# A change to a kernel

A Trainium2 kernel in Tile for eight cores. Each change is traced through the code before it is run; then its result is given, and at the end why.

## The inputs

From the reference program:

~~~python
D_MODEL = 1024
BATCH = 1
SEQ = 512
DEPTH = 2
CHUNK = 64
Q_BLOCK = 128
MIX_WIDTH = D_MODEL
FOX_HEADS = 8
FOX_HEAD_DIM = 64
FOX_WIDTH = FOX_HEADS * FOX_HEAD_DIM
RET_HEADS = 4
RET_HEAD_DIM = 128
RET_WIDTH = RET_HEADS * RET_HEAD_DIM
IN_WIDTH = 3 * FOX_WIDTH + FOX_HEADS + 4 * RET_WIDTH
ROPE_BASE = 10000.0
N_GROUPS = 4
EXPERTS_PER_GROUP = 8
N_EXPERTS = N_GROUPS * EXPERTS_PER_GROUP
TOP_K_INNER = 2
D_EXPERT = D_MODEL // 2
DISPATCH_BLOCK = 128
RMS_EPS = 1e-6
kernel_name = 'hybrid_fox_retnet_hmoe_trunk'
_drawn_inputs = setup_float32
def setup_float32(seed: int = 0) -> dict:
    key = jax.random.key(0)
    ks = jax.random.split(key, 14)
    f32 = jnp.float32
    def nrm(k, shape, scale):
        return jax.random.normal(k, shape, f32) * scale
    return {
        'x': nrm(ks[0], (BATCH, SEQ, D_MODEL), 1.0),
        'norm_mix_w': 1.0 + nrm(ks[1], (DEPTH, D_MODEL), 0.1),
        'w_in': nrm(ks[2], (DEPTH, D_MODEL, IN_WIDTH), D_MODEL ** -0.5),
        'fox_forget_b': jax.random.uniform(ks[3], (DEPTH, FOX_HEADS), f32, 1.0, 3.0),
        'w_out': nrm(ks[4], (DEPTH, MIX_WIDTH, D_MODEL), MIX_WIDTH ** -0.5),
        'norm_ffn_w': 1.0 + nrm(ks[5], (DEPTH, D_MODEL), 0.1),
        'w_router_group': nrm(ks[6], (DEPTH, D_MODEL, N_GROUPS), D_MODEL ** -0.5),
        'b_router_group': nrm(ks[7], (DEPTH, N_GROUPS), 0.01),
        'w_router_expert': nrm(ks[8], (DEPTH, D_MODEL, N_EXPERTS), D_MODEL ** -0.5),
        'b_router_expert': nrm(ks[9], (DEPTH, N_EXPERTS), 0.01),
        'w_expert_gate': nrm(ks[10], (DEPTH, N_EXPERTS, D_MODEL, D_EXPERT), D_MODEL ** -0.5),
        'w_expert_up': nrm(ks[11], (DEPTH, N_EXPERTS, D_MODEL, D_EXPERT), D_MODEL ** -0.5),
        'w_expert_down': nrm(ks[12], (DEPTH, N_EXPERTS, D_EXPERT, D_MODEL), D_EXPERT ** -0.5),
        'norm_final_w': 1.0 + nrm(ks[13], (D_MODEL,), 0.1),
    }
def setup_float32(seed=0):
    import zlib
    import numpy as np
    out = dict(_drawn_inputs(seed))
    spreads = {}
    factors = {'b_router_group': 3.272}
    for name, (base, spread) in spreads.items():
        noise = np.random.default_rng([zlib.crc32(name.encode()), seed]).standard_normal(out[name].shape)
        drawn = base * np.exp(spread * noise) if base else spread * noise
        out[name] = __import__('jax').numpy.asarray(drawn.astype(out[name].dtype))
    for name, factor in factors.items():
        out[name] = (out[name] * factor).astype(out[name].dtype)
    return out
def setup_inputs():
    return {k: jnp.asarray(v).astype(jnp.bfloat16) for k, v in setup_float32(0).items()}
~~~

## The kernel

This version passes the check below.

~~~python
import numpy as np
import ml_dtypes
from concourse import mybir
import concourse.bass as bass
F32, BF, HF, U32 = mybir.dt.float32, mybir.dt.bfloat16, mybir.dt.float16, mybir.dt.uint32
ACT, ALU, AX = mybir.ActivationFunctionType, mybir.AluOpType, mybir.AxisListType
G8 = [list(range(8))]
EPS = 1e-6
NEG = -1e30
CAP = 56
def input_shard_spec():
    return {}
def _consts():
    P = 128
    p = np.arange(P)
    cols = {}
    cols["ident"] = np.eye(P)
    cols["m2"] = (p[:, None] % 64 == p[None, :] % 64) / 1024.0
    e = np.zeros((P, P))
    e[0, :64] = 1
    e[1, 64:] = 1
    cols["esel"] = e
    cols["iota"] = np.tile(np.arange(64), (P, 1))
    cols["ublk"] = (p[None, :] >= p[:, None]) * 0.125
    tri = np.zeros((P, P))
    for d in range(2):
        tri[:64, d * 64:(d + 1) * 64] = (np.arange(64)[:, None] < np.arange(64)[None, :])
    cols["tri"] = tri
    r = np.ones((P, 32))
    r[:, ::8] = 0
    cols["reset"] = r
    inv = 1.0 / (10000.0 ** (np.arange(64) / 64.0))
    ang = inv[:, None] * np.arange(512)[None, :]
    tab = np.stack([np.concatenate([np.cos(ang), np.cos(ang)], 0), np.concatenate([-np.sin(ang), np.sin(ang)], 0)], 1)
    off, o, arrs = {}, 0, []
    for k, v in cols.items():
        off[k] = (o, v.shape[1])
        o += v.shape[1]
        arrs.append(v)
    ch = np.concatenate(arrs, 1).astype(np.float16)
    cb = np.concatenate([np.eye(P), np.where(p[None, :] > p[:, None], NEG, 0.0)], 1).astype(np.float32).astype(ml_dtypes.bfloat16)
    D = np.zeros((4, P, 512))
    for h in range(4):
        lg = np.log(1.0 - 2.0 ** (-5.0 - h))
        l, j = p[:, None], np.arange(512)[None, :]
        ok = (l // 64 == j // 64) | (l < j)
        D[h] = np.where(ok, np.exp(lg * np.abs(j - l)), 0.0) * 128.0 ** -0.5
    return off, ch, cb, D.astype(np.float16), tab.astype(np.float16)
def kernel(tc, ins, outs):
    nc = tc.nc
    out = outs[0]
    off, ch_np, cb_np, d_np, tab_np = _consts()
    ch_d = nc.inline_tensor(ch_np, name="ch_np")
    tab_d = nc.inline_tensor(tab_np, name="tab_np")
    cb_d, d_d = nc.inline_tensor(cb_np, name="cb_np"), nc.inline_tensor(d_np, name="d_np")
    pid = nc.sync.partition_id()
    pidg = nc.gpsimd.partition_id()
    import contextlib
    st = contextlib.ExitStack()
    with st:
        cp = st.enter_context(tc.sbuf_pool(name="cp", bufs=1))
        wp = st.enter_context(tc.sbuf_pool(name="wp", bufs=1))
        ep = st.enter_context(tc.sbuf_pool(name="ep", bufs=4))
        sp_ = st.enter_context(tc.sbuf_pool(name="sp", bufs=1))
        s1p = st.enter_context(tc.sbuf_pool(name="s1p", bufs=1))
        s2 = st.enter_context(tc.sbuf_pool(name="s2", bufs=2))
        pp = st.enter_context(tc.psum_pool(name="pp", bufs=8))
        def ps(dt=F32, shape=(128, 512)):
            return pp.tile(list(shape), dt, name="ps", tag="ps")
        def bc(ap, axis, n):
            a = ap.unsqueeze(axis)
            shp = list(a.shape)
            shp[axis] = n
            return a.to_broadcast(shp)
        SYNC = mybir.DependencyInfo(mybir.DependencyClass.Sync, mybir.DependencyReason.DATA)
        def after(ins_, gate):
            if gate is not None:
                tc.add_manual_dep(ins_.ins, gate.ins.name, SYNC, reason="window")
            return ins_
        nc.scalar.preload_act_table_set("natural_log_exp_and_others")
        xob = cp.tile([128, 512], BF, name="xob")
        for h in range(2):
            nc.sync.dma_start(out=xob[h * 64:h * 64 + 64],
                              in_=ins["x"][0][bass.ds(pid * 64, 64), h * 512:(h + 1) * 512])
        ch = cp.tile([128, ch_np.shape[1]], HF, name="ch")
        nc.scalar.dma_start(out=ch[:], in_=ch_d[:, :])
        wrow = sp_.tile([2, 5, 512], BF, name="wrow", tag="b8a")
        nc.scalar.dma_start(out=wrow[:, 0:2], in_=ins["norm_mix_w"].rearrange("l (h f) -> h l f", h=2))
        nc.gpsimd.dma_start(out=wrow[:, 2:4], in_=ins["norm_ffn_w"].rearrange("l (h f) -> h l f", h=2))
        nc.gpsimd.dma_start(out=wrow[:, 4], in_=ins["norm_final_w"].rearrange("(h f) -> h f", h=2))
        WROW = {("mix", 0): 0, ("mix", 1): 1, ("ffn", 0): 2, ("ffn", 1): 3, "final": 4}
        C = {k: ch[:, o:o + n] for k, (o, n) in off.items()}
        Dt = cp.tile([128, 512], HF, name="Dt")
        tab = cp.tile([128, 2, 512], HF, name="tab")
        cb = cp.tile([128, 256], BF, name="cb")
        fbb = cp.tile([128, 2], BF, name="fbb")
        wn = cp.tile([128, 5, 512], BF, name="wn")
        wr = cp.tile([128, 2, 8, 40], BF, name="wr")
        br = cp.tile([1, 2, 40], BF, name="br")
        epsf = cp.tile([128, 1], F32, name="epsf")
        nc.gpsimd.memset(epsf[:], EPS)
        onef = cp.tile([128, 1], F32, name="onef")
        nc.gpsimd.memset(onef[:], 1.0)
        for l in range(2):
            nc.gpsimd.dma_start(out=fbb[:, l:l + 1],
                                in_=ins["fox_forget_b"][l:l + 1, bass.ds(pidg, 1)].to_broadcast([128, 1]))
        m2 = cp.tile([128, 128], F32, name="m2")
        nc.vector.tensor_copy(out=m2[:], in_=C["m2"])
        id32 = cp.tile([128, 128], F32, name="id32")
        ub32 = cp.tile([128, 128], F32, name="ub32")
        on32 = cp.tile([128, 128], F32, name="on32")
        ones = cp.tile([128, 128], HF, name="ones")
        fbf = cp.tile([128, 2], F32, name="fbf")
        qaug = cp.tile([128, 512], HF, name="qaug")
        kaug = cp.tile([128, 512], HF, name="kaug")
        spz = cp.tile([128, 2, 4], F32, name="spz")
        hl = cp.tile([128, 4, 64], HF, name="hl")
        iota4 = cp.tile([128, 64, 4], HF, name="iota4")
        aTs = [cp.tile([128, 4, 64], HF, name="aT%d" % g) for g in range(4)]
        def setup_later():
            nc.gpsimd.tensor_copy(out=id32[:], in_=C["ident"])
            nc.gpsimd.tensor_copy(out=ub32[:], in_=C["ublk"])
            nc.gpsimd.memset(on32[:], 0.125)
            nc.gpsimd.memset(ones[:], 1.0)
            nc.gpsimd.tensor_copy(out=fbf[:], in_=fbb[:])
            nc.gpsimd.memset(qaug[64:128], 8.0)
            nc.gpsimd.memset(kaug[64:128], 0.0)
            nc.gpsimd.memset(hl[:], 0.0)
            nc.gpsimd.tensor_copy(out=iota4[:], in_=bc(C["iota"], 2, 4))
            for g in range(4):
                nc.gpsimd.memset(aTs[g][:, :, CAP:64], 0.0)
            nc.gpsimd.memset(wr[:], 0.0)
            nc.gpsimd.memset(br[:], NEG)
        W = {}
        Q = []
        def q_win(l):
            w = ins["w_in"][l].rearrange("(k p) c -> p k c", p=128)
            od = pid % 2
            hh = pid // 2
            pieces = [(640, pid + 1536, 1), (384, pid * 64 + 1024, 64), (448, pid * 64 + 2568, 64),
                      (512, hh * 128 + (1 - od) * 64 + 2568, 64), (576, pid * 64 + 3080, 64),
                      (256, pid * 64, 64), (320, pid * 64 + 512, 64),
                      (0, hh * 128 + 1544, 128), (128, hh * 128 + 2056, 128)]
            def go(c, o, n):
                if c == 640:
                    W["win", l] = wp.tile([128, 8, 648], BF, name="win")
                return nc.sync.dma_start(out=W["win", l][:, :, c:c + n], in_=w[:, :, bass.ds(o, n)])
            for c, o, n in pieces:
                Q.append(lambda c=c, o=o, n=n: go(c, o, n))
        def q_wout(l):
            def go(s, v):
                if s == 0 and v == 0:
                    W["wout", l] = wp.tile([128, 8, 1024], BF, name="wout")
                return nc.sync.dma_start(out=W["wout", l][64 * s:64 * s + 64, 4 * v:4 * v + 4],
                                         in_=ins["w_out"][l][s * 512 + 256 * v:s * 512 + 256 * v + 256].rearrange("(r p) c -> p r c", p=64))
            def rows(s):
                if s == 0:
                    W["wout", l] = wp.tile([128, 8, 1024], BF, name="wout")
                return nc.sync.dma_start(out=W["wout", l][64 * s:64 * s + 64, 0], in_=ins["w_out"][l][bass.ds(pid * 64 + 512 * s, 64)])
            for s in range(2):
                if l == 0:
                    Q.append(lambda s=s: rows(s))
                else:
                    for v in range(2):
                        Q.append(lambda s=s, v=v: go(s, v))
        def q_exp(l, g, nm):
            K, N = (4, 1024) if nm == "w_expert_down" else (8, 512)
            def go(hf):
                if hf == 0:
                    W[nm, l, g] = ep.tile([128, K, N], BF, name=nm)
                src = ins[nm][l, bass.ds(pid + 8 * g, 1)].rearrange("e (p k) f -> p (e k) f" if nm == "w_expert_down" else "e (k p) f -> p (e k) f", p=128)
                if nm == "w_expert_down":
                    part = lambda ap: ap.rearrange("p k (h c f) -> p (k h) c f", h=2, c=2)[:, :, hf]
                else:
                    part = lambda ap: ap[:, hf * K // 2:(hf + 1) * K // 2]
                return nc.sync.dma_start(out=part(W[nm, l, g][:]), in_=part(src))
            return [lambda hf=hf: go(hf) for hf in range(2)]
        def q_experts(l):
            for g in range(4):
                Q.extend(q_exp(l, g, "w_expert_gate") + q_exp(l, g, "w_expert_up"))
            wd = [q_exp(l, g, "w_expert_down") for g in range(4)]
            Q.extend([wd[g][c] for c in range(2) for g in range(4)])
        def pump(n, gate=None):
            for _ in range(min(n, len(Q))):
                after(Q.pop(0)(), gate)
        def load_rest(gate):
            after(nc.sync.dma_start(out=tab[:], in_=tab_d[:, :, :]), gate)
            nc.sync.dma_start(out=cb[:], in_=cb_d[:, :])
            nc.sync.dma_start(out=Dt[:], in_=d_d[bass.ds(pid // 2, 1)].rearrange("a p f -> (a p) f"))
        def load_router(l, eng, gate):
            after(eng.dma_start(out=wr[:, l, :, 0:4], in_=ins["w_router_group"][l].rearrange("(k p) c -> p k c", p=128)), gate)
            eng.dma_start(out=wr[:, l, :, 8:40], in_=ins["w_router_expert"][l].rearrange("(k p) c -> p k c", p=128))
            if l == 0:
                eng.dma_start(out=br[:, :, 0:4], in_=ins["b_router_group"].rearrange("(a l) c -> a l c", a=1))
                eng.dma_start(out=br[:, :, 8:40], in_=ins["b_router_expert"].rearrange("(a l) c -> a l c", a=1))
        def warm(n):
            p = ps()
            return [nc.tensor.matmul(p[:], lhsT=C["ident"], rhs=bc(C["ident"], 1, 4), start=True, stop=True) for _ in range(n)]
        def rsqrt(o, i):
            t = s2.tile([128, 4], F32, name="rq")[:, 0:i.shape[1]]
            nc.scalar.activation(t, i, ACT.Ln, bias=epsf[:])
            nc.scalar.activation(o, t, ACT.Exp, scale=-0.5)
        def exchange(dsts, srcs, before=None, **kw):
            with tc.collective(replica_groups=G8, shared_outs=dsts, sems=len(dsts)) as cc:
                if before is not None:
                    before()
                incs = [cc.remote_dma_broadcast_einops(d, s, remote_sem=m, **kw) for d, s, m in zip(dsts, srcs, cc.sems)]
                for d, m, i in zip(dsts, cc.sems, incs):
                    cc.wait_inc(m, i, acquire=[d])
        def ag(dsts, srcs, pat):
            exchange(dsts, srcs, repeat=pat)
        def a2a(dsts, srcs, before=None):
            exchange(dsts, srcs, before, rearrange="R P S F -> S P R F")
        def resid(x):
            ph = [ps(F32, (128, 256)) for _ in range(2)]
            for c in range(2):
                nc.tensor.matmul(ph[c][:], lhsT=id32[:], rhs=x[:, 256 * c:256 * c + 256], start=True, stop=False, skip_group_check=True)
            return ph
        def normed(src, key, dt, name, early=0):
            jk = s1p.tile([128, 512], HF, name="jk", tag="t1")
            ssq = s1p.tile([128, 2], F32, name="ssq")
            xw = s2.tile([128, 512], F32, name="xw", tag="sw2")
            pm = ps(F32, (128, 1))
            if key == ("mix", 0):
                wn_row(0)
            for c in range(2):
                sl = slice(256 * c, 256 * c + 256)
                nc.scalar.activation(jk[:, sl], src[c][:], ACT.Square, accum_out=ssq[:, c:c + 1])
                gx = nc.vector.tensor_mul(out=xw[:, sl], in0=src[c][:], in1=wn[:, WROW[key], sl])
                if c == 0:
                    pump(early, gx)
                nc.tensor.matmul(pm[:], lhsT=m2[:], rhs=ssq[:, c:c + 1], start=(c == 0), stop=(c == 1))
            if key != "final" and key != ("mix", 0):
                warm(3)
            r = s1p.tile([128, 1], F32, name="rs")
            rsqrt(r[:], pm[:])
            hh = s1p.tile([128, 512], dt, name=name, tag="hh")
            g = nc.vector.tensor_scalar_mul(out=hh[:, 0:256], in0=xw[:, 0:256], scalar1=r[:])
            nc.scalar.activation(hh[:, 256:512], xw[:, 256:512], ACT.Copy, scale=r[:])
            return hh, g
        def keep(src):
            x = s2.tile([128, 512], F32, name="x")
            for c in range(2):
                nc.vector.tensor_copy(out=x[:, 256 * c:256 * c + 256], in_=src[c][:])
            return x
        def transposed(hh, dst):
            for a in range(2):
                pt = ps(HF, (128, 2, 2, 64))
                for j in range(2):
                    nc.tensor.transpose(pt[:, j].rearrange("p h t -> p (h t)"), hh[:, 256 * a + 128 * j:256 * a + 128 * j + 128], C["ident"])
                v = dst[:, a].rearrange("p (h j) t -> p j h t", h=2)
                if a == 0:
                    nc.vector.tensor_copy(out=v, in_=pt[:])
                else:
                    g = nc.scalar.copy(out=v, in_=pt[:])
            return g
        KF = [4 * h + 2 * a + j for a in range(2) for h in range(2) for j in range(2)]
        def mixer(l, src, x, bud):
            hh, gn = normed(src, ("mix", l), HF, "hh", bud[4])
            if x is None:
                x = keep(src)
            hTl = s1p.tile([128, 2, 4, 64], HF, name="hTl", tag="hl")
            g0 = transposed(hh, hTl[:])
            hT = sp_.tile([128, 8, 512], HF, name="hT", tag="b8c")
            ag([hT[:, 4 * a:4 * a + 4].rearrange("p k (r t) -> p k r t", r=8) for a in range(2)],
               [hTl[:, a] for a in range(2)], "R p k t -> S p k R t")
            if l == 0:
                pump(2, g0)
                load_rest(g0)
                load_router(0, nc.scalar, g0)
            if l == 0:
                for j in range(1, 5):
                    wn_row(j)
                pump(bud[0], g0)
                warm(bud[1])
            else:
                pump(bud[0], warm(bud[1])[4])
            win = W["win", l]
            fg = s1p.tile([128, 4, 65], F32, name="fg")
            vt = s1p.tile([128, 4, 192], HF, name="vt")
            pv = [ps() for _ in range(4)]
            for a in range(2):
                for i in range(4):
                    for k in range(4 * a, 4 * a + 4):
                        nc.tensor.matmul(pv[i][:, 0:257], lhsT=hT[:, k, 128 * i:128 * i + 128], rhs=win[:, KF[k], 384:641],
                                         start=(k == 0), stop=(k == 7))
                    if a == 1:
                        nc.vector.tensor_copy(out=fg[:, i], in_=pv[i][:, 192:257])
                        nc.scalar.copy(out=vt[:, i], in_=pv[i][:, 0:192])
            f = fg[:, :, 64]
            az = s1p.tile([128, 4], F32, name="az")
            mz = s1p.tile([128, 4], F32, name="mz")
            nc.scalar.activation(az[:], f, ACT.Abs, bias=fbf[:, l:l + 1])
            nc.vector.tensor_scalar(out=mz[:], in0=f, scalar1=fbf[:, l:l + 1], scalar2=0.0, op0=ALU.add, op1=ALU.min)
            ea = s1p.tile([128, 4], F32, name="ea")
            nc.scalar.activation(ea[:], az[:], ACT.Exp, scale=-1.0)
            la = s1p.tile([128, 4], F32, name="la")
            nc.scalar.activation(la[:], ea[:], ACT.Ln, bias=onef[:])
            nc.vector.tensor_sub(out=spz[:, 0], in0=la[:], in1=mz[:])
            spi = s1p.tile([128, 4], F32, name="spi")
            nc.vector.tensor_tensor_scan(out=spi[:], data0=ones[:, 0:4], data1=spz[:, 0], initial=0.0, op0=ALU.mult, op1=ALU.add)
            nc.vector.tensor_sub(out=spz[:, 1], in0=spi[:], in1=spz[:, 0])
            def proj(c, mid=None):
                ph = [ps(F32, (128, 256)) for _ in range(2)]
                for v in range(2):
                    if v == 1 and mid is not None:
                        mid()
                    for k in range(8):
                        nc.tensor.matmul(ph[v][:], lhsT=win[:, KF[k], c:c + 128], rhs=hT[:, k, 256 * v:256 * v + 256], start=(k == 0), stop=(k == 7))
                return ph
            tt = sp_.tile([128, 4, 512], HF, name="tt", tag="XT")
            def rotary(ph, i):
                sw = s2.tile([128, 512], F32, name="sw2")
                for v in range(2):
                    sl = slice(256 * v, 256 * v + 256)
                    nc.scalar.copy(out=sw[0:64, sl], in_=ph[v][64:128])
                    nc.scalar.copy(out=sw[64:128, sl], in_=ph[v][0:64])
                    nc.vector.tensor_mul(out=tt[:, 2 * i, sl], in0=ph[v][:], in1=tab[:, 0, sl])
                    nc.gpsimd.tensor_mul(out=tt[:, 2 * i + 1, sl], in0=sw[:, sl], in1=tab[:, 1, sl])
            def rot_add(i):
                rr = s2.tile([128, 512], HF, name="rr")
                for v in range(2):
                    sl = slice(256 * v, 256 * v + 256)
                    nc.vector.tensor_add(out=rr[:, sl], in0=tt[:, 2 * i, sl], in1=tt[:, 2 * i + 1, sl])
                return rr
            rotary(proj(0), 0)
            pcs = ps(F32, (128, 4))
            nc.tensor.matmul(pcs[:], lhsT=ub32[:], rhs=spz[:, 0], start=True, stop=False)
            nc.tensor.matmul(pcs[:], lhsT=on32[:], rhs=spz[:, 1], start=False, stop=True)
            nc.vector.tensor_copy(out=hl[:, :, 0], in_=pcs[:])
            nc.vector.tensor_sub(out=hl[:, :, 32], in0=pcs[:], in1=hl[:, :, 0])
            eg = s1p.tile([128, 4, 64], F32, name="eg")
            sg = s1p.tile([128, 4, 64], F32, name="sg")
            nc.scalar.activation(eg[:], fg[:, :, 0:64], ACT.Exp, scale=-1.0)
            nc.scalar.activation(eg[:], eg[:], ACT.Ln, bias=onef[:])
            nc.scalar.activation(eg[:], eg[:], ACT.Exp, scale=-1.0)
            nc.gpsimd.tensor_mul(out=sg[:], in0=eg[:], in1=fg[:, :, 0:64])
            rotary(proj(128), 1)
            rq = rot_add(0)
            pc = ps()
            def forget_rows():
                for b in range(4):
                    nc.tensor.matmul(pc[64:128, 128 * b:128 * b + 128], lhsT=hl[:, b], rhs=C["ident"], start=True, stop=True)
            pq = proj(256, forget_rows)
            nc.scalar.activation(qaug[0:64, 0:256], pq[0][0:64], ACT.Copy, scale=0.125)
            nc.scalar.copy(out=kaug[0:64, 0:256], in_=pq[0][64:128])
            nc.scalar.copy(out=kaug[64:97], in_=pc[64:97])
            rk = rot_add(1)
            nc.scalar.copy(out=kaug[0:64, 256:512], in_=pq[1][64:128])
            nc.scalar.activation(qaug[0:64, 256:512], pq[1][0:64], ACT.Copy, scale=0.125)
            mixed = s1p.tile([128, 4, 128], HF, name="mixed")
            rsum = s1p.tile([128, 4], F32, name="rsum")
            prT = sp_.tile([128, 4, 512], HF, name="prT", tag="Pm")
            sda = sp_.tile([128, 4, 512], HF, name="sda", tag="Y")
            nm = s1p.tile([128, 4], F32, name="nm")
            pTa = sp_.tile([128, 2, 512], HF, name="pTa", tag="PT")
            pTb = s1p.tile([128, 2, 512], HF, name="pTb")
            def ret_scores(i):
                n = 512 - 128 * i
                p = ps()
                nc.tensor.matmul(p[:, 0:n], lhsT=rk[:, 128 * i:128 * i + 128], rhs=rq[:, 128 * i:512], start=True, stop=True)
                nc.vector.tensor_mul(out=sda[:, i, 0:n], in0=p[:, 0:n], in1=Dt[:, 0:n])
            def fox_scores(i):
                n = 128 * (i + 1)
                p = ps()
                qs = qaug[0:97, 128 * i:128 * i + 128]
                if i:
                    nc.tensor.matmul(p[:, 0:n - 128], lhsT=qs, rhs=kaug[0:97, 0:n - 128], start=True, stop=True)
                nc.tensor.matmul(p[:, n - 128:n], lhsT=qs, rhs=kaug[0:97, n - 128:n], start=True, stop=False)
                nc.tensor.matmul(p[:, n - 128:n], lhsT=cb[:, 0:128], rhs=cb[:, 128:256], start=False, stop=True)
                nc.vector.tensor_reduce(out=nm[:, i:i + 1], in_=p[:, 0:n], axis=AX.X, op=ALU.max, negate=True)
                return lambda: nc.scalar.activation(prT[:, i, 0:n], p[:, 0:n], ACT.Exp, bias=nm[:, i:i + 1], accum_out=rsum[:, i:i + 1])
            def fox_transposes(i):
                n = 128 * (i + 1)
                pt = ps(HF, (128, 512))
                for j in range(i + 1):
                    nc.tensor.transpose(pt[:, 128 * j:128 * j + 128], prT[:, i, 128 * j:128 * j + 128], C["ident"])
                pT = (pTa if i >= 2 else pTb)[:, i % 2]
                (nc.vector.tensor_copy if i >= 2 else nc.scalar.copy)(out=pT[:, 0:n], in_=pt[:, 0:n])
                return pT
            def fox_values(i, pT):
                for j in range(i + 1):
                    nc.tensor.matmul(po[:, i], lhsT=pT[:, 128 * j:128 * j + 128], rhs=vt[:, j, 0:64], start=(j == 0), stop=(j == i))
            po = ps(F32, (128, 4, 64))
            pro = [None] * 4
            rms = s1p.tile([128, 4], F32, name="rms")
            jr = s1p.tile([128, 128], HF, name="jr")
            gated = s1p.tile([128, 4, 64], F32, name="gated", tag="eg")
            def ret_values(j):
                pro[j] = ps(F32, (128, 128))
                for i in range(j + 1):
                    nc.tensor.matmul(pro[j][:], lhsT=sda[:, i, 128 * (j - i):128 * (j - i) + 128], rhs=vt[:, i, 64:192], start=(i == 0), stop=(i == j))
                nc.scalar.activation(jr[:], pro[j][:], ACT.Square, scale=128.0 ** -0.5, accum_out=rms[:, j:j + 1])
            e1 = fox_scores(1)
            e0 = fox_scores(0)
            ret_scores(0)
            e1()
            e0()
            e3 = fox_scores(3)
            ret_scores(1)
            e2 = fox_scores(2)
            ret_scores(2)
            ret_scores(3)
            p1 = fox_transposes(1)
            p0 = fox_transposes(0)
            e3()
            e2()
            ret_values(0)
            ret_values(1)
            p3 = fox_transposes(3)
            ret_values(2)
            p2 = fox_transposes(2)
            ret_values(3)
            fox_values(1, p1)
            fox_values(0, p0)
            fox_values(3, p3)
            fox_values(2, p2)
            rsqrt(rms[:], rms[:])
            rr_ = s1p.tile([128, 4], F32, name="rrs")
            nc.vector.reciprocal(out=rr_[:], in_=rsum[:])
            for j in range(3):
                nc.vector.tensor_mul(out=gated[:, j], in0=pro[j][:, 0:64], in1=sg[:, j])
            nc.vector.tensor_tensor(out=mixed[:, :, 0:64], in0=po[:], in1=bc(rr_[:], 2, 64), op=ALU.mult)
            nc.vector.tensor_mul(out=gated[:, 3], in0=pro[3][:, 0:64], in1=sg[:, 3])
            nc.vector.tensor_tensor(out=mixed[:, :, 64:128], in0=gated[:], in1=bc(rms[:], 2, 64), op=ALU.mult)
            warm(bud[2])
            pm = ps(HF, (128, 512))
            for i in range(4):
                nc.tensor.transpose(pm[:, 128 * i:128 * i + 128], mixed[:, i], C["ident"])
            mT = s1p.tile([128, 8, 64], HF, name="mT")
            g3 = nc.vector.tensor_copy(out=mT[:].rearrange("p a b -> p (a b)"), in_=pm[:])
            if l == 0:
                wk = W["wout", 0]
                cs = sp_.tile([128, 2, 8, 256], HF, name="ws", tag="b8b")
                for c in range(2):
                    for i in range(4):
                        p = ps(F32, (128, 2, 256))
                        for r in range(2):
                            for h in range(2):
                                nc.tensor.matmul(p[64 * h:64 * h + 64, r], lhsT=mT[:, 2 * i + r], rhs=wk[:, 0, 512 * h + 256 * c:512 * h + 256 * c + 256],
                                                 start=(r == 0), stop=True, skip_group_check=True)
                        g4 = (nc.scalar.copy if i % 2 == 0 else nc.vector.tensor_copy)(out=cs[:, c, 2 * i:2 * i + 2], in_=p[:])
                return reduce_scatter(cs, x, bud[3], g4, 4)
            mr = s1p.tile([128, 8, 64], HF, name="mr")
            a2a([mr[:]], [mT[:]])
            pump(bud[3], g3)
            pw = resid(x)
            warm(4)
            wout = W["wout", l]
            for c in range(2):
                for r in range(8):
                    for h in range(2):
                        nc.tensor.matmul(pw[c][64 * h:64 * h + 64], lhsT=mr[:, r], rhs=wout[:, r, 512 * h + 256 * c:512 * h + 256 * c + 256],
                                         start=False, stop=(r == 7), skip_group_check=True)
            return pw
        def reduce_scatter(cs, x, n, gate, nwarm, before=None, late=0):
            cr = sp_.tile([128, 2, 8, 256], HF, name="cr", tag="b8c")
            a2a([cr[:, c] for c in range(2)], [cs[:, c] for c in range(2)], before)
            pump(n, gate)
            p = resid(x)
            pump(late, warm(nwarm)[0])
            for c in range(2):
                for R in range(8):
                    nc.tensor.matmul(p[c][:], lhsT=C["ident"], rhs=cr[:, c, R], start=False, stop=(R == 7), skip_group_check=True)
            return p
        def overflow(l, every, cs, wov):
            hTa = [sp_.tile([128, 4, 512], HF, name="hTa%d" % h, tag=t) for h, t in enumerate(("Y", "Pm"))]
            for R in range(8):
                pt = ps(HF, (128, 4, 2, 64))
                for j in range(4):
                    nc.tensor.transpose(pt[:, j].rearrange("p h t -> p (h t)"), every[:, R, 128 * j:128 * j + 128], C["ident"])
                for h in range(2):
                    nc.vector.tensor_copy(out=hTa[h][:, :, 64 * R:64 * R + 64], in_=pt[:, :, h])
            with tc.For_i(0, 4, 1) as g:
                with tc.For_i(0, 4, 1) as mm:
                    wgu = sp_.tile([128, 2, 8, 128], BF, name="wgu", tag="XT")
                    wda = sp_.tile([128, 1024], BF, name="wda", tag="PT")
                    for w, nm in enumerate(("w_expert_gate", "w_expert_up")):
                        src = ins[nm][l, bass.ds(pid + 8 * g, 1)].rearrange("e (k p) f -> p (e k) f", p=128)
                        nc.sync.dma_start(out=wgu[:, w], in_=src[:, :, bass.ds(mm * 128, 128)])
                    src = ins["w_expert_down"][l, bass.ds(pid + 8 * g, 1)].rearrange("e f c -> (e f) c")
                    nc.sync.dma_start(out=wda[:, 0:1024], in_=src[bass.ds(mm * 128, 128)])
                    pgu = [ps(), ps()]
                    for w in range(2):
                        for k in range(8):
                            nc.tensor.matmul(pgu[w][:], lhsT=wgu[:, w, k], rhs=hTa[k // 4][:, k % 4], start=(k == 0), stop=(k == 7))
                    th = s2.tile([128, 512], F32, name="tho", tag="sw2")
                    nc.scalar.activation(th[:], pgu[0][:], ACT.Exp, scale=-1.0)
                    nc.scalar.activation(th[:], th[:], ACT.Ln, bias=onef[:])
                    nc.scalar.activation(th[:], th[:], ACT.Exp, scale=-1.0)
                    nc.vector.tensor_mul(out=th[:], in0=th[:], in1=pgu[0][:])
                    aT = s2.tile([128, 512], HF, name="aTo", tag="rr")
                    nc.vector.tensor_mul(out=aT[:], in0=th[:], in1=pgu[1][:])
                    wog = s1p.tile([128, 8], F32, name="wog")
                    nc.vector.tensor_copy(out=wog[:], in_=wov[:, bass.ds(g, 1)].rearrange("p a r -> p (a r)"))
                    for R in range(8):
                        p = ps()
                        for h in range(2):
                            nc.tensor.matmul(p[64 * h:64 * h + 64], lhsT=aT[:, 64 * R:64 * R + 64], rhs=wda[:, 512 * h:512 * h + 512], start=True, stop=True)
                        po = s2.tile([128, 2, 256], F32, name="po", tag="sw2")
                        nc.vector.tensor_scalar_mul(out=po[:], in0=p[:].rearrange("p (c f) -> p c f", c=2), scalar1=wog[:, R:R + 1])
                        nc.gpsimd.tensor_add(out=cs[:, :, R], in0=cs[:, :, R], in1=po[:])
        def moe(l, src, bud):
            hh, gn = normed(src, ("ffn", l), HF, "hh")
            x = keep(src)
            every = sp_.tile([128, 8, 512], HF, name="every", tag="b8a")
            ag([every[:]], [hh[:]], "R p f -> S p R f")
            pump(bud[0], gn)
            hTb = sp_.tile([128, 2, 4, 64], HF, name="hTb", tag="XT")
            g0 = transposed(hh, hTb[:])
            pl = ps(F32, (128, 40))
            nc.tensor.matmul(pl[:], lhsT=ones[0:1, 0:128], rhs=br[0:1, l], start=True, stop=False, skip_group_check=True)
            for k in range(8):
                for d in range(2):
                    nc.tensor.matmul(pl[64 * d:64 * d + 64], lhsT=hTb[:, k // 4, k % 4], rhs=wr[:, l, KF[k]],
                                     start=False, stop=(k == 7), skip_group_check=True)
            gm = s1p.tile([128, 8], F32, name="gm")
            gi = s1p.tile([128, 8], U32, name="gi")
            nc.vector.max(out=gm[:], in_=pl[:, 0:8])
            nc.vector.max_index(out=gi[:], in_max=gm[:], in_values=pl[:, 0:8])
            gif = s1p.tile([128, 1], F32, name="gif")
            nc.vector.tensor_copy(out=gif[:], in_=gi[:, 0:1])
            oh = s1p.tile([128, 4], F32, name="oh")
            nc.vector.tensor_scalar(out=oh[:], in0=C["iota"][:, 0:4], scalar1=gif[:], scalar2=NEG, op0=ALU.not_equal, op1=ALU.mult)
            em = s1p.tile([128, 8, 4], F32, name="em")
            nc.vector.tensor_tensor(out=em[:], in0=pl[:, 8:40].rearrange("p (g e) -> p e g", g=4), in1=bc(oh[:], 1, 8), op=ALU.add)
            emf = em[:].rearrange("p e g -> p (e g)")
            ngm = s1p.tile([128, 1], F32, name="ngm")
            nc.gpsimd.tensor_scalar_mul(out=ngm[:], in0=gm[:, 0:1], scalar1=-1.0)
            ge = s1p.tile([128, 4], F32, name="ge")
            gs = s1p.tile([128, 1], F32, name="gs")
            nc.scalar.activation(ge[:], pl[:, 0:4], ACT.Exp, bias=ngm[:], accum_out=gs[:])
            e8 = s1p.tile([128, 8], F32, name="e8")
            ei = s1p.tile([128, 8], U32, name="ei")
            nc.vector.max(out=e8[:], in_=emf)
            d = s1p.tile([128, 1], F32, name="d")
            nc.vector.tensor_sub(out=d[:], in0=e8[:, 1:2], in1=e8[:, 0:1])
            ed = s1p.tile([128, 1], F32, name="ed")
            nc.scalar.activation(ed[:], d[:], ACT.Exp)
            nc.vector.max_index(out=ei[:], in_max=e8[:], in_values=emf)
            eif = s1p.tile([128, 2], F32, name="eif")
            nc.vector.tensor_copy(out=eif[:], in_=ei[:, 0:2])
            io32 = C["iota"][:, 0:32]
            k1 = s1p.tile([128, 32], F32, name="k1")
            k2 = s1p.tile([128, 32], F32, name="k2")
            nc.vector.tensor_scalar(out=k1[:], in0=io32, scalar1=eif[:, 0:1], scalar2=None, op0=ALU.is_equal)
            nc.vector.tensor_scalar(out=k2[:], in0=io32, scalar1=eif[:, 1:2], scalar2=ed[:], op0=ALU.is_equal, op1=ALU.mult)
            den = s1p.tile([128, 1], F32, name="den")
            nc.vector.scalar_tensor_tensor(out=den[:], in0=ed[:], scalar=1.0, in1=gs[:], op0=ALU.add, op1=ALU.mult)
            w1 = s1p.tile([128, 1], F32, name="w1")
            nc.vector.reciprocal(out=w1[:], in_=den[:])
            nc.vector.tensor_add(out=k1[:], in0=k1[:], in1=k2[:])
            Wt = s1p.tile([128, 8, 4], F32, name="Wt")
            g1 = nc.vector.tensor_scalar_mul(out=Wt[:].rearrange("p e g -> p (e g)"), in0=k1[:], scalar1=w1[:])
            rw = s1p.tile([128, 8, 4], F32, name="rw")
            a2a([rw[:]], [Wt[:]])
            pump(bud[1], warm(bud[2])[-1])
            m = s1p.tile([128, 4, 8], HF, name="m")
            gd = nc.vector.tensor_scalar(out=m[:].rearrange("p g r -> p r g"), in0=rw[:], scalar1=0.0, scalar2=None, op0=ALU.is_gt)
            pump(bud[3], gd)
            mf = m[:].rearrange("p g r -> p (g r)")
            inc = s1p.tile([128, 32], F32, name="inc")
            nc.vector.tensor_tensor_scan(out=inc[:], data0=C["reset"], data1=mf, initial=0.0, op0=ALU.mult, op1=ALU.add)
            exc = s1p.tile([128, 32], HF, name="exc")
            nc.vector.tensor_sub(out=exc[:], in0=inc[:], in1=mf)
            pp_ = ps(F32, (128, 32))
            nc.tensor.matmul(pp_[:], lhsT=C["tri"][0:64], rhs=mf[0:64], start=True, stop=False)
            nc.tensor.matmul(pp_[:], lhsT=ones[0:64, 0:128], rhs=exc[0:64], start=False, stop=True)
            warm(2)
            am = s1p.tile([128, 32], F32, name="am")
            nc.vector.tensor_scalar(out=am[:], in0=mf, scalar1=-1000.0, scalar2=1000.0, op0=ALU.mult, op1=ALU.add)
            pos = s1p.tile([128, 8, 4], HF, name="pos")
            posg = pos[:].rearrange("p r g -> p g r")
            gr = lambda ap: ap.rearrange("p (g r) -> p g r", g=4)
            nc.vector.tensor_add(out=posg, in0=gr(am[:]), in1=gr(pp_[:]))
            Pm = sp_.tile([128, 8, 64, 4], HF, name="Pm", tag="Pm")
            pxs = [ps(F32, (128, 2, 64, 4)) for _ in range(4)]
            def gather(R, j):
                for h in range(2):
                    nc.tensor.matmul(pxs[2 * h + j // 2][:, j % 2, 0:CAP],
                                     lhsT=every[64 * h:64 * h + 64, R, 128 * j:128 * j + 128],
                                     rhs=Pm[64 * h:64 * h + 64, R, 0:CAP], start=(R == 0 and j % 2 == 0), stop=(R == 7), skip_group_check=True)
            XT = sp_.tile([128, 8, 4, CAP], HF, name="XT", tag="XT")
            for R in range(8):
                nc.vector.tensor_tensor(out=Pm[:, R], in0=iota4[:], in1=bc(pos[:, R], 1, 64), op=ALU.is_equal)
                for j in range(2):
                    gather(R, j)
            def take(h, j, n):
                for i in range(n):
                    q = pxs[2 * h + j // 2][:, j % 2 + i, 0:CAP].rearrange("p s g -> p g s")
                    (nc.scalar.copy if h == 0 else nc.vector.tensor_copy)(out=XT[:, 4 * h + j + i], in_=q)
            take(0, 0, 2)
            take(1, 0, 2)
            for j in range(2, 4):
                for R in range(8):
                    gather(R, j)
            take(0, 2, 2)
            take(1, 2, 2)
            PT = sp_.tile([128, 2, 8, 64], HF, name="PT", tag="PT")
            for pr in range(2):
                pT = ps(HF, (128, 8, 64))
                for R in range(8):
                    for q in range(2):
                        nc.tensor.transpose(pT[64 * q:64 * q + 64, R], Pm[0:64, R, :, 2 * pr + q], C["ident"][0:64, 0:64])
                (nc.scalar.copy if pr == 0 else nc.vector.tensor_copy)(out=PT[:, pr], in_=pT[:])
            wc = s1p.tile([128, 8], F32, name="wc")
            nc.vector.reduce_sum(out=wc[:], in_=rw[:], axis=AX.X)
            wov = s1p.tile([128, 4, 8], F32, name="wov")
            nc.vector.scalar_tensor_tensor(out=wov[:], in0=posg, scalar=float(CAP), in1=rw[:].rearrange("p r g -> p g r"), op0=ALU.is_ge, op1=ALU.mult)
            ovm = s1p.tile([128, 32], HF, name="ovm")
            nc.vector.scalar_tensor_tensor(out=gr(ovm[:]), in0=posg, scalar=float(CAP), in1=gr(mf), op0=ALU.is_ge, op1=ALU.mult)
            nov = s1p.tile([1, 1], F32, name="nov")
            novi = s1p.tile([1, 1], mybir.dt.int32, name="novi")
            def count_over():
                pv = ps(F32, (1, 32))
                nc.tensor.matmul(pv[:], lhsT=ones[0:64, 0:1], rhs=ovm[0:64], start=True, stop=True)
                nc.vector.reduce_sum(out=nov[:], in_=pv[:], axis=AX.X)
                nc.vector.tensor_copy(out=novi[:], in_=nov[:])
            Y = sp_.tile([128, 2, 2, 2, 256], HF, name="Y", tag="Y")
            def gate_up(g):
                p = ps(F32, (128, 2, 4, CAP))
                for w, nm in enumerate(("w_expert_gate", "w_expert_up")):
                    for mm in range(4):
                        for k in range(8):
                            nc.tensor.matmul(p[:, w, mm], lhsT=W[nm, l, g][:, k, mm::4], rhs=XT[:, k, g],
                                             start=(k == 0), stop=(k == 7), skip_group_check=True)
                th = s2.tile([128, 4, CAP], F32, name="th", tag="sw2")
                nc.scalar.activation(th[:], p[:, 0], ACT.Exp, scale=-1.0)
                nc.scalar.activation(th[:], th[:], ACT.Ln, bias=onef[:])
                nc.scalar.activation(th[:], th[:], ACT.Exp, scale=-1.0)
                s1 = s2.tile([128, 4, CAP], F32, name="s1", tag="rr")
                nc.vector.tensor_mul(out=s1[:], in0=th[:], in1=p[:, 0])
                nc.vector.tensor_mul(out=aTs[g][:, :, 0:CAP], in0=s1[:], in1=p[:, 1])
            cs = sp_.tile([128, 2, 8, 256], HF, name="cs", tag="b8b")
            def down(pr, c):
                py = ps(F32, (128, 2, 256))
                for mm in range(4):
                    for q in range(2):
                        nc.tensor.matmul(py[64 * q:64 * q + 64], lhsT=aTs[2 * pr + q][:, mm],
                                         rhs=W["w_expert_down", l, 2 * pr + q][:, mm].rearrange("p (h c f) -> p h c f", h=2, c=2)[:, :, c],
                                         start=(mm == 0), stop=(mm == 3), skip_group_check=True)
                (nc.scalar.copy if pr == 0 else nc.vector.tensor_copy)(out=Y[:, pr, c], in_=py[:])
            pcb = {}
            def combine(c, pr, pairs=range(4)):
                for i in pairs:
                    if pr == 0:
                        pcb[c, i] = ps(F32, (128, 2, 256))
                    p = pcb[c, i]
                    for S in range(2):
                        for h in range(2):
                            nc.tensor.matmul(p[64 * h:64 * h + 64, S], lhsT=PT[:, pr, 2 * i + S], rhs=Y[:, pr, c, h],
                                             start=(pr == 0 and S == 0), stop=(pr == 1), skip_group_check=True)
                    if pr == 0:
                        continue
                    if i % 2 == 0:
                        for S in range(2):
                            gc = nc.scalar.activation(cs[:, c, 2 * i + S], p[:, S], ACT.Copy, scale=wc[:, 2 * i + S:2 * i + S + 1])
                        if c == 0 and i == 0:
                            pump(bud[4], gc)
                    else:
                        nc.vector.tensor_tensor(out=cs[:, c, 2 * i:2 * i + 2], in0=p[:], in1=bc(wc[:, 2 * i:2 * i + 2], 2, 256), op=ALU.mult)
            gate_up(0)
            count_over()
            gate_up(1)
            gate_up(2)
            down(0, 0)
            gate_up(3)
            if l == 0:
                combine(0, 0)
                down(0, 1)
                down(1, 0)
                combine(1, 0, range(2))
                combine(0, 1)
                down(1, 1)
                combine(1, 0, range(2, 4))
            else:
                down(0, 1)
                combine(0, 0)
                down(1, 0)
                down(1, 1)
                combine(0, 1)
                combine(1, 0)
            combine(1, 1)
            def rest():
                over = nc.values_load(novi[0:1, 0:1], min_val=0, max_val=2048)
                with tc.If(over > 0):
                    overflow(l, every, cs, wov)
            return reduce_scatter(cs, x, 0, None, bud[6], rest, bud[5])
        q_win(0)
        q_wout(0)
        q_experts(0)
        pump(7)
        def wn_row(j):
            p = ps()
            nc.tensor.matmul(p[:], lhsT=C["esel"][0:2], rhs=wrow[:, j], start=True, stop=True)
            nc.scalar.copy(out=wn[:, j], in_=p[:])
        setup_later()
        BUD = [
            ((11, 4, 4, 2, 0), (1, 1, 15, 16, 2, 3, 4)),
            ((13, 8, 4, 2, 0), (1, 1, 15, 99, 0, 0, 4)),
        ]
        EN = mybir.EngineType
        with tc.manual_schedule(engines={EN.PE, EN.Activation, EN.DVE, EN.SP}):
            pw = mixer(0, [xob[:, 0:256], xob[:, 256:512]], None, BUD[0][0])
            q_win(1)
            q_wout(1)
            Q.append(lambda: nc.sync.dma_start(out=wr[:, 1, :, 0:4], in_=ins["w_router_group"][1].rearrange("(k p) c -> p k c", p=128)))
            Q.append(lambda: nc.sync.dma_start(out=wr[:, 1, :, 8:40], in_=ins["w_router_expert"][1].rearrange("(k p) c -> p k c", p=128)))
            p = moe(0, pw, BUD[0][1])
            q_experts(1)
            pw = mixer(1, p, None, BUD[1][0])
            p = moe(1, pw, BUD[1][1])
            fo, _ = normed(p, "final", BF, "fo")
            fa = sp_.tile([128, 2, 8, 256], BF, name="fa", tag="b8a")
            ag([fa[:, c] for c in range(2)], [fo[:, 256 * c:256 * c + 256] for c in range(2)], "R p f -> S p R f")
            ov = out[0].rearrange("(r t) (h c f) -> c h t r f", t=64, h=2, c=2)
            for c in range(2):
                for h in range(2):
                    (nc.sync if h == 0 else nc.scalar).dma_start(out=ov[c, h], in_=fa[64 * h:64 * h + 64, c])
~~~

## The check

Each version is built for the chip and then run in the instruction-level simulator with its race detector on. The run must end, and the outputs must be finite and agree with the reference within bounds. A version can fail by a data race, a semaphore race, a deadlock, NaN or inf, wrong values, a read of memory that it has not written, or a refusal by the build. The simulator fills memory that was never written with NaN and refuses most reads of bytes that still belong to an earlier tile. Tile gives a tile its slot at its first write; tiles of one tag take their slots in the order in which the code first writes them, while other ready work may be reordered; a deadlock over slots is found when the kernel is built.

## Change 1, to the kernel above

~~~diff
--- before.py
+++ after.py
@@ -455,10 +455,11 @@
             return pw
         def reduce_scatter(cs, x, n, gate, nwarm, before=None, late=0):
             cr = sp_.tile([128, 2, 8, 256], HF, name="cr", tag="b8c")
+            p = resid(x)
+            pw = warm(nwarm)
             a2a([cr[:, c] for c in range(2)], [cs[:, c] for c in range(2)], before)
             pump(n, gate)
-            p = resid(x)
-            pump(late, warm(nwarm)[0])
+            pump(late, pw[0])
             for c in range(2):
                 for R in range(8):
                     nc.tensor.matmul(p[c][:], lhsT=C["ident"], rhs=cr[:, c, R], start=False, stop=(R == 7), skip_group_check=True)
@@ -554,7 +555,7 @@
             g1 = nc.vector.tensor_scalar_mul(out=Wt[:].rearrange("p e g -> p (e g)"), in0=k1[:], scalar1=w1[:])
             rw = s1p.tile([128, 8, 4], F32, name="rw")
             a2a([rw[:]], [Wt[:]])
-            pump(bud[1], warm(bud[2])[-1])
+            pump(bud[1], warm(bud[2])[-3])
             m = s1p.tile([128, 4, 8], HF, name="m")
             gd = nc.vector.tensor_scalar(out=m[:].rearrange("p g r -> p r g"), in0=rw[:], scalar1=0.0, scalar2=None, op0=ALU.is_gt)
             pump(bud[3], gd)
@@ -665,21 +666,13 @@
             gate_up(2)
             down(0, 0)
             gate_up(3)
-            if l == 0:
-                combine(0, 0)
-                down(0, 1)
-                down(1, 0)
-                combine(1, 0, range(2))
-                combine(0, 1)
-                down(1, 1)
-                combine(1, 0, range(2, 4))
-            else:
-                down(0, 1)
-                combine(0, 0)
-                down(1, 0)
-                down(1, 1)
-                combine(0, 1)
-                combine(1, 0)
+            combine(0, 0)
+            down(0, 1)
+            down(1, 0)
+            combine(1, 0, range(2))
+            combine(0, 1)
+            down(1, 1)
+            combine(1, 0, range(2, 4))
             combine(1, 1)
             def rest():
                 over = nc.values_load(novi[0:1, 0:1], min_val=0, max_val=2048)
@@ -696,8 +689,8 @@
             nc.scalar.copy(out=wn[:, j], in_=p[:])
         setup_later()
         BUD = [
-            ((11, 4, 4, 2, 0), (1, 1, 15, 16, 2, 3, 4)),
-            ((13, 8, 4, 2, 0), (1, 1, 15, 99, 0, 0, 4)),
+            ((11, 4, 4, 2, 0), (1, 1, 15, 17, 2, 3, 2)),
+            ((13, 8, 4, 3, 0), (1, 1, 14, 99, 0, 0, 2)),
         ]
         EN = mybir.EngineType
         with tc.manual_schedule(engines={EN.PE, EN.Activation, EN.DVE, EN.SP}):
~~~

### Trace

1. The diff in order.
- `reduce_scatter`: `p = resid(x)` (two `ps` tiles) and `pw = warm(nwarm)` (one `ps` tile) move ahead of `a2a`. The late pump is gated by `pw[0]`, now issued before the collective and before `rest`.
- `moe`: the `pump(bud[1], ...)` gate becomes the third-last warm matmul instead of the last.
- `moe`: the layer-1 order of `down`/`combine` becomes the layer-0 order. This touches `Y`, `PT`, `pcb`, `cs` and tag `ps`.
- `BUD`: moe 0 `bud[3]` 16 to 17 and `bud[6]` 4 to 2; mixer 1 `bud[3]` 2 to 3; moe 1 `bud[2]` 15 to 14 and `bud[6]` 4 to 2.

2. Operands of the moved `resid`. It reads `id32`, written in `setup_later`, and `x`. In `moe`, `x = keep(src)` runs near the top. In mixer 0, `x` is None at the call, so `x = keep(src)` fills it after `normed`. Both writers precede the new place. Tag `x` has two buffers, and no later tile takes the slot of the open `x` before its last read. TensorE reads SBUF and writes PSUM, which is legal.

3. Can the moved tiles run `ps` out of slots? There are 8 slots.
- At the end of `moe`, `combine(1, 1)` works on four tiles `pcb[1, 0..3]`. The four `pcb[0, i]` were last read by the copies inside `combine(0, 1)`, and the `py` tiles by the copies in `down`. All of these are issued earlier on ScalarE and VectorE.
- Live at most: 4 `pcb` + 2 `resid` + 1 `warm` = 7.
- If PE reaches `resid` early, it waits only for those earlier copies, whose matmuls are already issued on PE. No waiter needs a later PE instruction.
- In mixer 0, the eight `p` tiles of the `cs` loop are each freed by their own copy, so `resid` waits on copies of finished matmuls. No cycle arises.

4. Can `overflow` starve while `resid` stays open? `before()` runs inside the collective, after `resid` now. `overflow` wants one `pt` at a time, then two `pgu`, then one `p` per `R`. Two `resid` banks stay held, leaving six, and the warm and `pcb` tiles drain. The demand is about three or four, so it fits.

5. Does anything between corrupt the open accumulation? `resid` writes `ph[c]` with `start=True`. The Trainium skill's PSUM page says such a matmul clears bits over its own 2 KiB bank in the quadrants written, and only that bank. Each `ps` tile is padded to a bank and a live tile's bank is not shared, so the warm matmuls and the `overflow` matmuls with `start=True` clear other banks. The later `lhsT=C["ident"], rhs=cr[:, c, R]` with `start=False` finds the bits of all 256 columns set on all four quadrants and adds. The sum `x + 8 terms` is unchanged.

6. Is `cr` disturbed? It has tag `b8c`, shared with `hT`. Its first write is still the collective, and the moved matmuls touch neither. The last `hT` readers are the projections, issued well before. The acquire `cc.wait_inc(m, i, acquire=[d])` still precedes the reads of `cr`, which come after `a2a` in PE order.

7. The gate `pw[0]` now precedes `tc.If(over > 0)`, while the three late DMAs of moe 0 follow it on SP. Could this wait be unmeetable? The matmul sits before the conditional on PE and runs on every path; the SP DMAs are also outside it. Data dependences across the same conditional already exist, such as `cs` written before and sent after. In moe 1 `late` is 0, so no gated DMA exists; mixer 0 passes the default `late=0`. `pw[0]` exists: `nwarm` is 4 in mixer 0 and 2 in both `moe` calls. The local name `pw` hides no needed value.

8. The gate `warm(bud[2])[-3]`: the lists hold 15 and 14 matmuls, so index 12 or 11 exists. The gate only starts a DMA slightly sooner; slot release of the destination is a separate dependence.

9. Layer-1 order, by hand. `down(pr, c)` writes `Y[:, pr, c]`; `combine(c, pr)` reads it.
- `combine(0,0)` needs `down(0,0)`: issued before `gate_up(3)`.
- `combine(1,0,range(2))` needs `down(0,1)`: issued.
- `combine(0,1)` needs `down(1,0)`: issued.
- `combine(1,0,range(2,4))` creates `pcb[1,2]` and `pcb[1,3]` before `combine(1,1)` uses all four.

Slots: four `pcb[0,*]`, two `py`, two `pcb[1,*]` make 8 at most, and each `py` is freed by its copy without later PE work. `down(1,1)` takes a slot freed by a `py` copy or by `combine(0,1)`. The last two `pcb` follow in the same way. `start=(pr == 0 and S == 0)` is the first matmul in its bank and quadrants, and `S == 1` uses the other 256 columns with clear bits, so values hold.

10. Pump counts. The initial queue is 9 + 2 + 24 = 35. After 7, 28. Mixer 0 takes 2, 11 and 2, leaving 13 of experts 0 (5 gate/up, 8 down). Layer-1 `win` 9, `wout` 4 and `wr` 2 are added: 28.
- moe 0 takes 1, 1, 17: the 13 expert pieces, then `win` pieces 1 to 6. Nine are left. All layer-0 experts are therefore queued before `gate_up(0)`.
- `bud[4]=2`: `win` 7 and 8. `late=3`: `win` 9 and two `wout`. Four are left (2 `wout`, 2 `wr`).
- 24 experts are added: 28. Mixer 1 takes 13 (2 `wout`, 2 `wr`, 9 experts), leaving 15, then 3, leaving 12. moe 1 takes 1, 1 and the remaining 10 through 99.

`win` is whole before mixer 1 projects, `wout` before its output matmuls, and `wr` before moe 1 routes.

11. Does the earlier `win` or `wout` piece meet a held slot? `wp` has one buffer per tag. The layer-0 `win` was last read in mixer 0's projections and `wout` in its `cs` loop, both before moe 0's PE work. The third piece in mixer 1 writes an expert slot of `ep` last read in moe 0. SP, kept in order, waits only on finished or earlier work.

12. Forecast. The riskiest new access is the pair of `resid` banks held open across the conditional and the exchange. Step 5's bank separation and the count of 7 of 8 slots close it. The gate crossing the conditional leaves a small doubt about the builder, with no printed line against it. The queue totals and the `Y` order hold, so a pass is expected.

Verdict before the run: it passes the check (chance of passing: 84 in 100).

### Result

The version deadlocked.

~~~text
concourse.bass_interp.DeadlockException: Deadlock detected!
Tile ps_1356 (needed by I-1353, BassTileConditionalBlock from kernel.py::679) is waiting for a slot of tag 'ps' (without tag= or offset=, a tile's tag is its name) of pool 'pp' (bufs=8); only 2 of that tag's slots are held (by ps_1330, ps_1331), but this control-flow block can't start until as many are free as its body uses.
If the tiles on a line above must be live at the same time, raise bufs= for their tag or give some of them another tag.
Core 0, ins I-1516, InstRemoteDMABroadcastHostgenTriggerAnt from kernel.py::207 deadlocked waiting for instruction I-1509, InstTensorTensor from kernel.py::503 to complete in instruction I-1516
Core 0, ins I-1516, InstRemoteDMABroadcastHostgenTriggerAnt from kernel.py::207 deadlocked waiting for instruction I-1473, InstTensorTensor from kernel.py::503 to complete in instruction I-1516
Core 0, ins I-1517, InstRemoteDMABroadcastHostgenTriggerAnt from kernel.py::207 deadlocked waiting
~~~

## Trying a fix

Line 679 is `with tc.If(over > 0)`. Its block needs its own `ps` slots free before it starts; `ps_1330` and `ps_1331` are held. These are the two `resid` tiles, open across `before()` and closed only by the `cr` matmuls after the block. `overflow` creates eight `pt`, then two `pgu` and eight `p` per loop body, so it likely claims all 8 slots; six remain. Step 4 counted tiles live at once instead. The broadcasts at 207 wait for the `cs` additions at 503 inside the block; the last printed line is cut. The moved `p = resid(x)` set this off. With `before` given, `resid` can go back behind `a2a`. Mixer 0 passes none and can keep it early, and `warm` holds nothing after its last matmul.

~~~diff
--- before.py
+++ after.py
@@ -456,8 +456,10 @@
         def reduce_scatter(cs, x, n, gate, nwarm, before=None, late=0):
             cr = sp_.tile([128, 2, 8, 256], HF, name="cr", tag="b8c")
-            p = resid(x)
+            p = resid(x) if before is None else None
             pw = warm(nwarm)
             a2a([cr[:, c] for c in range(2)], [cs[:, c] for c in range(2)], before)
             pump(n, gate)
+            if p is None:
+                p = resid(x)
             pump(late, pw[0])
             for c in range(2):
~~~

Before the block in `moe`, only the `pcb` tiles and one `warm` tile can remain, and each is released by work ahead of the block, so all 8 slots come free. `resid` then opens after it, as in the passing kernel. The remaining new risk is the gate `pw[0]` reaching across the conditional to the late DMAs, or a hidden fault in the layer-1 order; layer 0 already runs that order, so both weigh little. Chance of passing: 90 in 100.

The patched version passed the check.

The run confirms that the build and the check pass once `resid` follows the conditional in `moe`. It does not test the claim of all 8 slots: with 2 held, the message shows only that the body uses more than six. Nor does it test any hunk alone, and the patched version was not run on a chip. The patch cures the fault. It gives up the early `resid` in both `moe` calls and keeps it in mixer 0. Another place to mend may be `overflow`, if its body can be made to use at most six `ps` slots.

## Why change 1 failed

The rule comes from the message: a control-flow block "can't start until as many are free as its body uses", so a tile held across the block and not used in it takes its slot from the block's share. Before the change, `p = resid(x)` stood after `a2a`, behind the block, and every earlier `ps` tile could be released by work that did not depend on the block.

On a chip. The build stops while the instructions are being ordered, so no program exists and nothing reaches a chip.

The trace in hindsight. Step 4 went wrong. It met the right place and closed it with "The demand is about three or four, so it fits." That assumed without checking that a conditional takes its slots one tile at a time, as straight-line code does.

Step 3's figure of 7 live tiles does not include the block's demand, and step 12 relied on it to close the risk. Step 3's "No waiter needs a later PE instruction" fails once the block is counted as a waiter: it waits for slots that stay held at least until the later matmuls on `cr`. Step 7 treated the conditional as a question of gates, while the cycle runs through slots. The queue totals of step 10, the `Y` order of step 9 and the warm indices of step 8 hold, and the patched version passes with them unchanged.

To carry over. When a change leaves a tile live across a Tile control-flow block, with its first write ahead of the block, its last use behind it and no use inside it, add the slots held across the block to what the block's whole body uses of that tag, which can be as many as the tag has, not to a peak of live tiles counted by hand. Then check whether releasing those held slots depends on the block itself.
